# Layer 0 grouped RMS norm: the partition-sum matmul on split float32r operands, its scratch tiles, and the order of the norm against the other streams

A Trainium2 kernel in Tile, reviewed for correctness before it was run.

## The reference

~~~python
import math, functools
import jax, jax.numpy as jnp
from jax import lax
import numpy as np
D_MODEL = 1024
BATCH = 1
SEQ = 1024
DEPTH = 2
N_MIXERS = 3
CHUNK = 128
NORM_EPS = 1e-6
OUT_SCALE = 0.5
SSD_EXPAND = 2
SSD_DI = SSD_EXPAND * D_MODEL
SSD_HEADDIM = 64
SSD_HEADS = SSD_DI // SSD_HEADDIM
SSD_GROUPS = 8
SSD_STATE = 128
SSD_CONV = 4
SSD_CONV_DIM = SSD_DI + 2 * SSD_GROUPS * SSD_STATE
SSD_IN = SSD_DI + SSD_CONV_DIM + SSD_HEADS
DT_MIN = 0.001
DT_MAX = 0.1
RET_HEADS = 4
RET_DK = D_MODEL // RET_HEADS
RET_DV = 2 * RET_DK
RET_DVTOT = RET_HEADS * RET_DV
RET_THETA = 10000.0
RET_IN = 2 * RET_HEADS * RET_DK + 2 * RET_DVTOT
DSA_HEADS = 16
DSA_HEADDIM = 64
DSA_KV_HEADS = 4
DSA_GQA = DSA_HEADS // DSA_KV_HEADS
DSA_WIDTH = DSA_HEADS * DSA_HEADDIM
IDX_HEADS = 16
IDX_DIM = 64
TOPK_MAX = 256
Q_BLOCK = 128
ROPE_THETA = 500000.0
ROPE_FRACTION = 4
DSA_SPLITS = (DSA_WIDTH, DSA_KV_HEADS * DSA_HEADDIM, DSA_KV_HEADS * DSA_HEADDIM,
              DSA_WIDTH, IDX_HEADS * IDX_DIM, IDX_DIM, IDX_HEADS)
DSA_IN = sum(DSA_SPLITS)
kernel_name = "hybrid_ssd_retention_dsa_trunk"
def _rmsnorm(x, g):
    xf = x.astype(jnp.float32)
    y = xf * lax.rsqrt(jnp.mean(xf * xf, axis=-1, keepdims=True) + NORM_EPS)
    return (y * g.astype(jnp.float32)).astype(x.dtype)
def _rope(x, pos, inv_freq):
    half = inv_freq.shape[0]
    r = 2 * half
    ang = pos.astype(jnp.float32)[..., None] * inv_freq
    cos = jnp.cos(ang)[:, :, None, :]
    sin = jnp.sin(ang)[:, :, None, :]
    x1 = x[..., :half].astype(jnp.float32)
    x2 = x[..., half:r].astype(jnp.float32)
    rot = jnp.concatenate([x1 * cos - x2 * sin, x2 * cos + x1 * sin], axis=-1).astype(x.dtype)
    return jnp.concatenate([rot, x[..., r:]], axis=-1)
def _partial_inv_freq(head_dim):
    r = head_dim // ROPE_FRACTION
    return jnp.float32(ROPE_THETA) ** (-jnp.arange(0, r, 2, dtype=jnp.float32) / r)
def _split(t, sizes):
    idx = list(np.cumsum(sizes)[:-1])
    return jnp.split(t, idx, axis=-1)
def _causal_dwconv(x, w, b):
    c = x.shape[-1]
    y = lax.conv_general_dilated(x, w[:, None, :].astype(x.dtype), window_strides=(1,),
                                 padding=[(SSD_CONV - 1, 0)],
                                 dimension_numbers=("NWC", "WIO", "NWC"),
                                 feature_group_count=c)
    return y + b
def _ssd_chunked(xs, dt, bm, cm, a_log):
    f32 = jnp.float32
    b, L = xs.shape[:2]
    nc = L // CHUNK
    hpg = SSD_HEADS // SSD_GROUPS
    A = -jnp.exp(a_log.astype(f32))
    X = (xs * dt[..., None]).reshape(b, nc, CHUNK, SSD_GROUPS, hpg, SSD_HEADDIM)
    a = (dt * A).reshape(b, nc, CHUNK, SSD_GROUPS, hpg)
    bc = bm.reshape(b, nc, CHUNK, SSD_GROUPS, SSD_STATE)
    cc = cm.reshape(b, nc, CHUNK, SSD_GROUPS, SSD_STATE)
    a_cum = jnp.cumsum(a, axis=2)
    a_t = jnp.moveaxis(a_cum, 2, -1)
    causal = jnp.tril(jnp.ones((CHUNK, CHUNK), dtype=bool))
    decay = jnp.exp(jnp.where(causal, a_t[..., :, None] - a_t[..., None, :], -jnp.inf))
    cb = jnp.einsum("bclgn,bcsgn->bcgls", cc, bc)
    y_diag = jnp.einsum("bcgels,bcsgep->bclgep", cb[:, :, :, None] * decay, X)
    to_end = jnp.exp(a_cum[:, :, -1:] - a_cum)
    states = jnp.einsum("bclgn,bclgep->bcgepn", bc, X * to_end[..., None])
    chunk_decay = jnp.exp(a_cum[:, :, -1])
    def step(s, inp):
        st, dec = inp
        return dec[..., None, None] * s + st, s
    s0 = jnp.zeros((b, SSD_GROUPS, hpg, SSD_HEADDIM, SSD_STATE), f32)
    _, prev = lax.scan(step, s0, (jnp.moveaxis(states, 1, 0), jnp.moveaxis(chunk_decay, 1, 0)))
    y_off = jnp.einsum("bclgn,cbgepn->bclgep", cc, prev) * jnp.exp(a_cum)[..., None]
    return (y_diag + y_off).reshape(b, L, SSD_HEADS, SSD_HEADDIM)
def _ssd_mixer(h, w_in, conv_w, conv_b, dt_bias, a_log, d_skip, gnorm, w_out):
    f32 = jnp.float32
    b, L, _ = h.shape
    z, xbc, dt = _split(h @ w_in, (SSD_DI, SSD_CONV_DIM, SSD_HEADS))
    xbc = jax.nn.silu(_causal_dwconv(xbc, conv_w, conv_b))
    xs, bm, cm = _split(xbc.astype(f32), (SSD_DI, SSD_GROUPS * SSD_STATE, SSD_GROUPS * SSD_STATE))
    xs = xs.reshape(b, L, SSD_HEADS, SSD_HEADDIM)
    dt = jax.nn.softplus(dt.astype(f32) + dt_bias.astype(f32))
    y = _ssd_chunked(xs, dt, bm.reshape(b, L, SSD_GROUPS, SSD_STATE),
                     cm.reshape(b, L, SSD_GROUPS, SSD_STATE), a_log)
    y = y + d_skip.astype(f32)[:, None] * xs
    y = y.reshape(b, L, SSD_DI) * jax.nn.silu(z.astype(f32))
    y = _rmsnorm(y.reshape(b, L, SSD_GROUPS, SSD_DI // SSD_GROUPS),
                 gnorm.reshape(SSD_GROUPS, SSD_DI // SSD_GROUPS)).reshape(b, L, SSD_DI)
    return y.astype(h.dtype) @ w_out
def _retention_chunked(q, k, v):
    f32 = jnp.float32
    b, L = q.shape[:2]
    nc = L // CHUNK
    log_g = jnp.log1p(-jnp.exp2(-5.0 - jnp.arange(RET_HEADS, dtype=f32)))
    qc = q.astype(f32).reshape(b, nc, CHUNK, RET_HEADS, RET_DK)
    kc = k.astype(f32).reshape(b, nc, CHUNK, RET_HEADS, RET_DK)
    vc = v.astype(f32).reshape(b, nc, CHUNK, RET_HEADS, RET_DV)
    i = jnp.arange(CHUNK, dtype=f32)
    diff = i[:, None] - i[None, :]
    intra = jnp.where(diff >= 0, jnp.exp(jnp.maximum(diff, 0.0)[None] * log_g[:, None, None]), 0.0)
    scores = jnp.einsum("bclhd,bcshd->bchls", qc, kc) * intra
    o_intra = jnp.einsum("bchls,bcshe->bclhe", scores, vc)
    k_dec = kc * jnp.exp((CHUNK - 1 - i)[:, None] * log_g)[:, :, None]
    chunk_kv = jnp.einsum("bclhd,bclhe->bchde", k_dec, vc)
    chunk_decay = jnp.exp(CHUNK * log_g)
    def step(s, kv):
        return chunk_decay[:, None, None] * s + kv, s
    s0 = jnp.zeros((b, RET_HEADS, RET_DK, RET_DV), f32)
    _, prev = lax.scan(step, s0, jnp.moveaxis(chunk_kv, 1, 0))
    q_dec = qc * jnp.exp((i + 1.0)[:, None] * log_g)[:, :, None]
    o_cross = jnp.einsum("bclhd,cbhde->bclhe", q_dec, prev)
    return (o_intra + o_cross).reshape(b, L, RET_HEADS, RET_DV)
def _retention_mixer(h, positions, w_in, gnorm, w_out):
    f32 = jnp.float32
    b, L, _ = h.shape
    q, k, v, g = _split(h @ w_in, (RET_HEADS * RET_DK, RET_HEADS * RET_DK, RET_DVTOT, RET_DVTOT))
    inv = 1.0 / (jnp.float32(RET_THETA) ** jnp.linspace(0.0, 1.0, RET_DK // 2, dtype=f32))
    q = _rope(q.reshape(b, L, RET_HEADS, RET_DK), positions, inv)
    k = _rope(k.reshape(b, L, RET_HEADS, RET_DK), positions, inv) * (RET_DK ** -0.5)
    o = _retention_chunked(q, k, v.reshape(b, L, RET_HEADS, RET_DV))
    o = _rmsnorm(o, gnorm.reshape(RET_HEADS, RET_DV)).reshape(b, L, RET_DVTOT)
    o = o * jax.nn.silu(g.astype(f32))
    return o.astype(h.dtype) @ w_out
def _dsa_sparse_attention(q, k, v, qi, ki, wi, topk):
    f32 = jnp.float32
    L = q.shape[0]
    nb = L // Q_BLOCK
    key_pos = jnp.arange(L)
    kif = ki.astype(f32)
    def block(args):
        qb, qib, wb, j = args
        q_pos = j * Q_BLOCK + jnp.arange(Q_BLOCK)
        rel = jax.nn.relu(jnp.einsum("thd,sd->ths", qib.astype(f32), kif) * (IDX_DIM ** -0.5))
        score = jnp.einsum("th,ths->ts", wb.astype(f32), rel)
        score = jnp.where(key_pos[None, :] <= q_pos[:, None], score, -jnp.inf)
        _, sel = lax.top_k(score, topk)
        valid = sel <= q_pos[:, None]
        ks = k[sel].astype(f32)
        vs = v[sel].astype(f32)
        qg = qb.reshape(Q_BLOCK, DSA_KV_HEADS, DSA_GQA, DSA_HEADDIM).astype(f32)
        logits = jnp.einsum("tngd,tknd->tngk", qg, ks) * (DSA_HEADDIM ** -0.5)
        logits = jnp.where(valid[:, None, None, :], logits, -jnp.inf)
        p = jax.nn.softmax(logits, axis=-1)
        ob = jnp.einsum("tngk,tknd->tngd", p, vs)
        return ob.reshape(Q_BLOCK, DSA_HEADS, DSA_HEADDIM).astype(q.dtype)
    blocks = (q.reshape(nb, Q_BLOCK, DSA_HEADS, DSA_HEADDIM),
              qi.reshape(nb, Q_BLOCK, IDX_HEADS, IDX_DIM),
              wi.reshape(nb, Q_BLOCK, IDX_HEADS),
              jnp.arange(nb))
    return lax.map(block, blocks).reshape(L, DSA_HEADS, DSA_HEADDIM)
def _dsa_mixer(h, positions, w_in, idx_knorm, w_out):
    f32 = jnp.float32
    b, L, _ = h.shape
    q, k, v, g, qi, ki, wi = _split(h @ w_in, DSA_SPLITS)
    inv_a = _partial_inv_freq(DSA_HEADDIM)
    inv_i = _partial_inv_freq(IDX_DIM)
    q = _rope(q.reshape(b, L, DSA_HEADS, DSA_HEADDIM), positions, inv_a)
    k = _rope(k.reshape(b, L, DSA_KV_HEADS, DSA_HEADDIM), positions, inv_a)
    v = v.reshape(b, L, DSA_KV_HEADS, DSA_HEADDIM)
    qi = _rope(qi.reshape(b, L, IDX_HEADS, IDX_DIM), positions, inv_i)
    ki = _rope(_rmsnorm(ki, idx_knorm)[:, :, None, :], positions, inv_i)[:, :, 0, :]
    wi = wi * (IDX_HEADS ** -0.5)
    topk = min(TOPK_MAX, L // 4)
    o = jax.vmap(functools.partial(_dsa_sparse_attention, topk=topk))(q, k, v, qi, ki, wi)
    o = o.reshape(b, L, DSA_WIDTH).astype(f32) * jax.nn.silu(g.astype(f32))
    return o.astype(h.dtype) @ w_out
def _gain(key, n):
    return 1.0 + 0.02 * jax.random.normal(key, (n,), jnp.float32)
def _ssd_params(key, p):
    k = jax.random.split(key, 9)
    dt = jnp.exp(jax.random.uniform(k[3], (SSD_HEADS,), jnp.float32,
                                    minval=math.log(DT_MIN), maxval=math.log(DT_MAX)))
    return {
        p + "norm": _gain(k[0], D_MODEL),
        p + "w_in": jax.random.normal(k[1], (D_MODEL, SSD_IN), jnp.float32) * D_MODEL ** -0.5,
        p + "conv_w": jax.random.normal(k[2], (SSD_CONV, SSD_CONV_DIM), jnp.float32) * SSD_CONV ** -0.5,
        p + "conv_b": 0.02 * jax.random.normal(k[4], (SSD_CONV_DIM,), jnp.float32),
        p + "dt_bias": dt + jnp.log(-jnp.expm1(-dt)),
        p + "a_log": jnp.log(jax.random.uniform(k[5], (SSD_HEADS,), jnp.float32, minval=1.0, maxval=16.0)),
        p + "d_skip": _gain(k[6], SSD_HEADS),
        p + "gnorm": _gain(k[7], SSD_DI),
        p + "w_out": jax.random.normal(k[8], (SSD_DI, D_MODEL), jnp.float32) * SSD_DI ** -0.5 * OUT_SCALE,
    }
def _ret_params(key, p):
    k = jax.random.split(key, 4)
    return {
        p + "norm": _gain(k[0], D_MODEL),
        p + "w_in": jax.random.normal(k[1], (D_MODEL, RET_IN), jnp.float32) * D_MODEL ** -0.5,
        p + "gnorm": _gain(k[2], RET_DVTOT),
        p + "w_out": jax.random.normal(k[3], (RET_DVTOT, D_MODEL), jnp.float32) * RET_DVTOT ** -0.5 * OUT_SCALE,
    }
def _dsa_params(key, p):
    k = jax.random.split(key, 4)
    return {
        p + "norm": _gain(k[0], D_MODEL),
        p + "w_in": jax.random.normal(k[1], (D_MODEL, DSA_IN), jnp.float32) * D_MODEL ** -0.5,
        p + "idx_knorm": _gain(k[2], IDX_DIM),
        p + "w_out": jax.random.normal(k[3], (DSA_WIDTH, D_MODEL), jnp.float32) * DSA_WIDTH ** -0.5 * OUT_SCALE,
    }
def setup_inputs(seed: int = 0) -> dict:
    key = jax.random.key(seed)
    kx, k0, k1, k2, k3, kf = jax.random.split(key, 6)
    inputs = {
        "x": jax.random.normal(kx, (BATCH, SEQ, D_MODEL), jnp.float32),
        "positions": jnp.broadcast_to(jnp.arange(SEQ, dtype=jnp.int32), (BATCH, SEQ)),
    }
    inputs.update(_ssd_params(k0, "l0_"))
    inputs.update(_ret_params(k1, "l1_"))
    inputs.update(_dsa_params(k2, "l2_"))
    inputs.update(_ssd_params(k3, "l3_"))
    inputs["final_norm"] = _gain(kf, D_MODEL)
    return inputs
def reference(x, positions,
              l0_norm, l0_w_in, l0_conv_w, l0_conv_b, l0_dt_bias, l0_a_log, l0_d_skip, l0_gnorm, l0_w_out,
              l1_norm, l1_w_in, l1_gnorm, l1_w_out,
              l2_norm, l2_w_in, l2_idx_knorm, l2_w_out,
              l3_norm, l3_w_in, l3_conv_w, l3_conv_b, l3_dt_bias, l3_a_log, l3_d_skip, l3_gnorm, l3_w_out,
              final_norm):
    layer_params = [
        (l0_norm, (l0_w_in, l0_conv_w, l0_conv_b, l0_dt_bias, l0_a_log, l0_d_skip, l0_gnorm, l0_w_out)),
        (l1_norm, (l1_w_in, l1_gnorm, l1_w_out)),
        (l2_norm, (l2_w_in, l2_idx_knorm, l2_w_out)),
        (l3_norm, (l3_w_in, l3_conv_w, l3_conv_b, l3_dt_bias, l3_a_log, l3_d_skip, l3_gnorm, l3_w_out)),
    ]
    h = x
    for i in range(DEPTH):
        norm_g, p = layer_params[i]
        hn = _rmsnorm(h, norm_g)
        kind = i % N_MIXERS
        if kind == 0:
            y = _ssd_mixer(hn, *p)
        elif kind == 1:
            y = _retention_mixer(hn, positions, *p)
        else:
            y = _dsa_mixer(hn, positions, *p)
        h = h + y
    return _rmsnorm(h, final_norm)
_drawn_inputs = setup_inputs
def setup_inputs(seed=0):
    import zlib
    import numpy as np
    out = dict(_drawn_inputs(seed))
    spreads = {}
    factors = {'l0_norm': 3.88,
     'l0_conv_b': 3.863,
     'l0_d_skip': 8.0,
     'l0_gnorm': 5.79,
     'l1_norm': 5.175,
     'l1_gnorm': 8.0,
     'final_norm': 2.702}
    for name, (base, spread) in spreads.items():
        noise = np.random.default_rng([zlib.crc32(name.encode()), seed]).standard_normal(out[name].shape)
        drawn = base * np.exp(spread * noise) if base else spread * noise
        out[name] = __import__('jax').numpy.asarray(drawn.astype(out[name].dtype))
    for name, factor in factors.items():
        out[name] = (out[name] * factor).astype(out[name].dtype)
    return out
~~~

## The kernel before

This version passed the check below.

Parts that the change does not touch are left out, as marked.

~~~python
import math
from contextlib import ExitStack
from fractions import Fraction
import numpy as np
import concourse.bacc as bacc
import concourse.bass as bass
import concourse.tile as tile
from concourse import mybir
from concourse.bass_utils import run_bass_kernel_spmd
F32 = mybir.dt.float32
F32R = mybir.dt.float32r
I32 = mybir.dt.int32
AF = mybir.ActivationFunctionType
ALU = mybir.AluOpType
PSUM = bass.MemoryType.PSUM
DRAM = bass.MemoryType.DRAM
P = 128
T = 1024
D = 1024
KT = D // P
NC = T // P
HALF = 512
EPS = 1e-6
SSD_G = 8
SSD_H = 32
SSD_HD = 64
RH = 4
DV = 512
MAGIC = 12582912.0
RSQRT_SEED = float(0x5F3759DF)
VO = dict(n0=0, gn0=8, n1=24, gn1=32, fn=48, dsk=56, cw=72, dtb=232, alog=264)
NV = 296
CO = dict(ident=0, tri=128, rowq=256, rowk=288, inv=320)
NCONST = 321
SCRATCH = 1024
LINE = 2048
XS = 1152
PAD = 1952
RPAD = 2016
def two_pi_parts(bits, count):
    rest = Fraction(884279719003555, 140737488355328) + Fraction(
        2 * 0x11A62633145C07, 2 ** 106
    ) + Fraction(2 * 0x0, 1)
    parts = []
    for _ in range(count):
        e = 0
        while Fraction(2) ** e > rest:
            e -= 1
        while Fraction(2) ** (e + 1) <= rest:
            e += 1
        q = Fraction(2) ** (e - bits + 1)
        part = (rest // q) * q
        parts.append(part)
        rest -= part
    return parts
class Ctx:
    pass
def merge(*seqs):
    gens = [[iter(q[0]), q[1], 0, q[2] if len(q) > 2 else 0.5] for q in seqs]
    while gens:
        gens.sort(key=lambda e: (e[2] + e[3]) / e[1])
        e = gens[0]
        try:
            next(e[0])
            e[2] += 1
        except StopIteration:
            gens.pop(0)
def take(gen, n):
    for _ in range(n):
        if next(gen, StopIteration) is StopIteration:
            return
        yield
def urgent(tc, gen):
    while True:
        with tc.high_priority():
            if next(gen, StopIteration) is StopIteration:
                return
        yield
def chain(*gens):
    for g in gens:
        yield from g
def drain(gen):
    for _ in gen:
        pass
def split(nc, hi, lo, src):
    nc.scalar.copy(hi, src)
    nc.vector.tensor_tensor(lo, src, hi.bitcast(F32), ALU.subtract)
class WStream:
    def __init__(self, nc, cx, srcs, ahead, name, pools=None):
        self.nc, self.cx, self.srcs, self.ahead, self.name = nc, cx, srcs, ahead, name
        self.pools = pools or [(cx.gp, 2)]
        self.ring = [pl for pl, n in self.pools for _ in range(n)]
        self.ready, self.next = [], 0
    def prep(self):
        i = self.next
        if i >= len(self.srcs):
            return
        nc = self.nc
        raw = self.cx.gp.tile([P, 1024], F32, tag="raw", bufs=self.cx.rawb, name=f"{self.name}r{i}")
        nc.sync.dma_start(raw, self.srcs[i])
        pool = self.ring[i % len(self.ring)]
        n = self.ring.count(pool)
        hi = pool.tile([P, 1024], F32R, tag="whi", bufs=n, name=f"{self.name}h{i}")
        lo = pool.tile([P, 1024], F32R, tag="wlo", bufs=n, name=f"{self.name}l{i}")
        split(nc, hi, lo, raw)
        self.ready.append((hi, lo))
        self.next += 1
    def get(self):
        while len(self.ready) < 1 + self.ahead and self.next < len(self.srcs):
            self.prep()
        return self.ready.pop(0)
def mm3(nc, ps, ahi, alo, bhi, blo, first, last):
    nc.tensor.matmul(ps, ahi, bhi, start=first, stop=False)
    nc.tensor.matmul(ps, ahi, blo, start=False, stop=False)
    nc.tensor.matmul(ps, alo, bhi, start=False, stop=last)
class Layer0:
    def __init__(self, tc, cx):
# ... lines 118 to 121 left out
        self.ps = self.es.enter_context(tc.tile_pool(name="ps0", bufs=1, space=PSUM))
        self.sb = self.es.enter_context(tc.tile_pool(name="sb0", bufs=1, side="right"))
        self.ident = con[:, CO["ident"] : CO["ident"] + P]
        self.ones, self.ones_r = cx.ones, cx.ones_r
        self.tri = con[:, CO["tri"] : CO["tri"] + P]
        idx = {}
        for g in range(SSD_G):
            for j in range(2):
                idx[("z", g, j)] = 2 * g + j
                idx[("x", g, j)] = 16 + 2 * g + j
            idx[("B", g)] = 32 + g
            idx[("C", g)] = 40 + g
        self.steps = [[("B", 0), ("C", 0), ("x", 0, 0), ("x", 0, 1)]]
        for g in range(SSD_G):
            nxt = [("B", g + 1), ("C", g + 1), ("x", g + 1, 0), ("x", g + 1, 1)] if g + 1 < SSD_G else []
            self.steps.append(nxt + [("z", g, 0), ("z", g, 1)])
        seq = [s for st in self.steps for s in st]
        self.ws = WStream(nc, cx, [cx.w0[idx[s]] for s in seq], 1, "w0")
        self.S = [dict() for _ in range(SSD_G)]
        self.rstd = self.tile([P, T], "rstd", 1, "rstd0")
        self.dt_ps, self.first_banks = {}, []
    def tile(self, shape, tag, bufs, name):
        return self.sb.tile(shape, F32, tag=tag, bufs=bufs, name=name)
    def xtile(self, name):
        return self.cx.xs.tile([P, XS], F32, tag="xs", bufs=8, name=name)
    def load_x(self):
        nc, cx = self.nc, self.cx
        self.xr = [self.tile([P, T], "yT", 4, f"xr{k}") for k in range(4)]
        for i in range(2):
            t = self.tile([P, 2, T], "acb", 2, f"xr{4 + 2 * i}")
            self.xr += [t[:, 0, :], t[:, 1, :]]
        self.hh = [cx.act.tile([P, T], F32R, tag="act", bufs=16, name=f"hh{k}") for k in range(KT)]
        self.hl = [cx.act.tile([P, T], F32R, tag="act", bufs=16, name=f"hl{k}") for k in range(KT)]
    def split_x(self, h):
        nc, cx = self.nc, self.cx
        sl = slice(h * HALF, (h + 1) * HALF)
        if h == 0:
            self.wdt = self.tile([P, KT * SSD_H], "xdt", 2, "wdt")
# ... lines 160 to 172 left out
        for k in range(KT):
# ... lines 174 to 176 left out
            nc.vector.scalar_tensor_tensor(
                self.hl[k][:, sl], xs, gain, self.hh[k][:, sl].bitcast(F32), ALU.mult, ALU.subtract
            )
    def squares(self, h):
# ... lines 181 to 190 left out
    def stats(self, h):
        nc, cx = self.nc, self.cx
        sl = slice(h * HALF, (h + 1) * HALF)
        pst = self.ps.tile([P, HALF], F32, tag="pst", bufs=1, name=f"st{h}")
        nc.tensor.matmul(pst, self.ones, self.xr[0][:, sl], start=True, stop=True)
        nc.scalar.activation(self.rstd[:, sl], pst, AF.Ln, scale=1.0 / D, bias=cx.eps)
        nc.scalar.activation(self.rstd[:, sl], self.rstd[:, sl], AF.Exp, scale=-0.5)
    def project(self, w, h, name):
        pt = self.first_banks.pop(0) if self.first_banks else self.cx.mm_tile(name)
        sl = slice(h * HALF, (h + 1) * HALF)
        for k in range(KT):
            ks = slice(k * P, (k + 1) * P)
            mm3(self.nc, pt, w[0][:, ks], w[1][:, ks], self.hh[k][:, sl], self.hl[k][:, sl], k == 0, k == KT - 1)
        return pt
    def dt_project(self, h):
        nc = self.nc
        sl = slice(h * HALF, (h + 1) * HALF)
        pt = self.dt_ps[h] = self.ps.tile([P, HALF], F32, tag="py", bufs=2, name=f"dt{h}")
        for k in range(KT):
            q = k % 4
            nc.tensor.matmul(
                pt[32 * q : 32 * q + 32], self.wdt[:, k * SSD_H : (k + 1) * SSD_H], self.xr[k][:, sl],
                start=k < 4, stop=k >= 4,
            )
    def decay(self):
        nc, cx, vec, ident = self.nc, self.cx, self.cx.vec, self.ident
        W = NC * SSD_H
        dtP = self.tile([P, T], "eab", 2, "dtP")
# ... lines 219 to 221 left out
        pre = self.tile([P, NC, SSD_H], "tof", 2, "dtpre")
        for h in range(2):
            pt = cx.mm_tile(f"dtt{h}")
            for c in range(4):
                nc.tensor.transpose(
                    pt[:, c * P : (c + 1) * P], dtP[:, h * HALF + c * P : h * HALF + (c + 1) * P], ident
                )
# ... lines 229 to 236 left out
        small = lambda nm: self.tile([P, W], nm, 1, nm)
        temp = lambda tag, nm: self.tile([P, W], tag, 2, nm)
# ... lines 239 to 258 left out
        pc = cx.mm_tile("pcum")
        nc.tensor.matmul(pc[:, :W], self.tri, a, start=True, stop=True)
        pw = cx.mm_tile("ptot")
        nc.tensor.matmul(pw[:, :W], self.ones, a, start=True, stop=True)
        self.acum, self.cdb, self.wde, self.dth = small("acum"), small("cdb"), small("wde"), small("dth")
        nc.vector.tensor_copy(self.acum, pc[:, :W])
# ... lines 265 to 271 left out
        acT = self.tile([P, 2 * P], "tof", 2, "acT")
        for i in range(2):
            nc.tensor.transpose(ptt[:, i * P : (i + 1) * P], self.acum[:, i * P : (i + 1) * P], ident)
        nc.vector.tensor_copy(acT, ptt[:, : 2 * P])
        acd = cx.dram.tile([NC * SSD_H, P], F32, name="acd")
        for i in range(2):
            nc.sync.dma_start(acd[i * P : (i + 1) * P, :], acT[:, i * P : (i + 1) * P])
        self.acd = (acd.tensor, acd.offset)
        self.dsk2 = vec[:, VO["dsk"] : VO["dsk"] + 16]
        nc.vector.tensor_scalar(self.dsk2, self.dsk2, 0.5, None, ALU.mult)
        self.mask4 = self.tile([P, P], "mask4", 1, "mask4")
        nc.vector.tensor_scalar(self.mask4, self.tri, 0.25, None, ALU.mult)
        yield
    def conv_unit(self, s):
# ... lines 286 to 298 left out
        acc = self.tile([P, T], "acc", 2, f"acc{ci}")
# ... lines 300 to 307 left out
    def z_unit(self, s):
# ... lines 309 to 311 left out
        w = self.tile([P, T], "w", 2, f"w{g}_{j}")
        for h in range(2):
            pt = self.project(ws, h, f"z{g}_{j}_{h}")
            sl = slice(h * HALF, (h + 1) * HALF)
            th = self.tile([P, HALF], "th", 1, f"tz{g}{j}{h}")
# ... lines 317 to 320 left out
        self.S[g][("z", j)] = w
    def units(self, lst):
        for s in lst:
            if s[0] == "z":
# ... lines 325 to 327 left out
    def load_decay(self, g, q):
        nc, st = self.nc, self.S[g]
        tensor, off = self.acd
        acb = st["acb", q] = self.tile([P, 4, 4, P], "acb", 2, f"acb{g}_{q}")
        nc.sync.dma_start(
            acb.rearrange("p c h l -> p c (h l)"),
            bass.AP(
                tensor=tensor, offset=off + (q * 4 * SSD_H + g * 4) * P,
                ap=[[0, P], [SSD_H * P, 4], [1, 4 * P]],
            ),
        )
    def front_pe(self, g, v):
        nc, st, ident = self.nc, self.S[g], self.ident
        BT, CT, X = st[("B",)], st[("C",)], [st[("x", 0)], st[("x", 1)]]
        pa = self.ps.tile([P, 2, 512], F32, tag="pa", bufs=1, name=f"pa{g}_{v}")
        for i in range(2):
            cs = slice((2 * v + i) * P, (2 * v + i + 1) * P)
            for j in range(2):
                nc.tensor.transpose(pa[:, i, j * P : (j + 1) * P], X[j][:, cs], ident)
            nc.tensor.transpose(pa[:, i, 2 * P : 3 * P], BT[:, cs], ident)
            nc.tensor.matmul(pa[:, i, 3 * P :], BT[:, cs], CT[:, cs], start=True, stop=True)
        return pa
    def front(self, g, v, pa):
# ... lines 351 to 358 left out
        bn = self.tile([P, 2, P], "bn", 2, f"bn{g}_{v}")
        cp = nc.scalar.copy(bn[:, :n, :], pa[:, :n, 2 * P : 3 * P])
        xde = self.tile([P, 2, 256], "xde", 2, f"xde{g}_{v}")
        nc.vector.tensor_tensor(hv(xde, n), hv(pa, n), bc(self.wde, n), ALU.mult)
        xdt = self.tile([P, 2, 256], "xdt", 2, f"xdt{g}_{v}")
        nc.vector.tensor_tensor(hv(xdt, 2), hv(pa, 2), bc(self.dth, 2), ALU.mult)
        cbm = self.tile([P, 2, P], "cbm", 2, f"cbm{g}_{v}")
# ... lines 366 to 369 left out
        ce = self.tile([P, 2, 4, P], "eab", 2, f"ce{g}_{v}")
# ... lines 371 to 387 left out
    def visit(self, k):
        nc = self.nc
        g, v = divmod(k, NC // 2)
        nx = divmod(k + 1, NC // 2) if k + 1 < SSD_G * NC // 2 else None
        if v % 2 == 0 and k:
            gq, q = divmod(k // 2 + 1, 2)
            if gq < SSD_G:
                self.load_decay(gq, q)
        if v == 0:
            self.S[g]["yT"] = [self.tile([P, T], "yT", 4, f"yT{g}_{j}") for j in range(2)]
# ... lines 398 to 404 left out
        pst = self.ps.tile([P, 2, 256], F32, tag="pst", bufs=1, name=f"pst{g}_{v}")
        for i, c in enumerate(grow):
            nc.tensor.matmul(pst[:, i, :], bn[:, i, :], xde[:, i, :], start=True, stop=True)
        state = st.get("state")
        for i, c in enumerate(chunks):
            before[c] = state
            if c not in grow:
                break
            s2 = self.tile([P, 256], "S", 3, f"S{g}_{c}")
            if state is None:
                nc.vector.tensor_copy(s2, pst[:, i, :])
            else:
                col = c * SSD_H + g * 4
                cd = self.cdb[:, col : col + 4].unsqueeze(2).to_broadcast([P, 4, 64])
                nc.gpsimd.tensor_tensor(hv(s2), hv(state), cd, ALU.mult)
                nc.vector.tensor_tensor(s2, s2, pst[:, i, :], ALU.add)
            state = s2
        st["state"] = state
        pa = self.front_pe(*nx) if nx else None
        py = self.ps.tile([P, 2, 2, P], F32, tag="py", bufs=2, name=f"py{g}_{v}")
        for i, c in enumerate(chunks):
            s = before[c]
            for j in range(2):
                out = [py[64 * hh : 64 * hh + 64, j, i, :] for hh in range(2)]
                for hh in range(2):
                    h = 2 * j + hh
                    nc.tensor.matmul(
                        out[hh], xdt[:, i, h * 64 : (h + 1) * 64], m[:, i, h, :], start=True, stop=s is None
                    )
                if s is not None:
                    for hh in range(2):
                        h = 2 * j + hh
                        nc.tensor.matmul(
                            out[hh], s[:, h * 64 : (h + 1) * 64], ce[:, i, h, :], start=False, stop=True
                        )
        cs = slice(2 * v * P, (2 * v + 2) * P)
        for j in range(2):
            nc.vector.scalar_tensor_tensor(
                yT[j][:, cs], X[j][:, cs], self.dsk2[:, 2 * g + j : 2 * g + j + 1],
                py[:, j].rearrange("p c l -> p (c l)"), ALU.mult, ALU.add,
            )
        self.fr = self.front(*nx, pa) if nx else None
    def visits(self):
        for k in range(SSD_G * NC // 2):
            self.visit(k)
            yield
    def norm(self, g, lo, hi):
        nc, cx, st = self.nc, self.cx, self.S[g]
        yT, n, sl = st["yT"], hi - lo, slice(lo, hi)
        for j in range(2):
            nc.vector.tensor_tensor(yT[j][:, sl], yT[j][:, sl], st[("z", j)][:, sl], ALU.mult)
        yield
        sq = [self.tile([P, T], "acc", 2, f"nsq{g}_{j}_{lo}") for j in range(2)]
        for j in range(2):
            nc.scalar.activation(sq[j][:, :n], yT[j][:, sl], AF.Square)
        nc.gpsimd.tensor_tensor(sq[0][:, :n], sq[0][:, :n], sq[1][:, :n], ALU.add)
        yield
        rs = sq[1]
        for b in range(n // HALF):
            bs = slice(b * HALF, (b + 1) * HALF)
            pn = cx.mm_tile(f"pn{g}_{lo}_{b}")
            nc.tensor.matmul(pn, self.ones, sq[0][:, bs], start=True, stop=True)
            nc.scalar.activation(rs[:, bs], pn, AF.Ln, scale=1.0 / 256, bias=cx.eps4)
        nc.scalar.activation(rs[:, :n], rs[:, :n], AF.Exp, scale=-0.5)
        for j in range(2):
            gcol = VO["gn0"] + 2 * g + j
            nc.vector.scalar_tensor_tensor(
                yT[j][:, sl], yT[j][:, sl], cx.vec[:, gcol : gcol + 1], rs[:, :n], ALU.mult, ALU.mult
            )
            nc.sync.dma_start(cx.ysp[2 * g + j][:, sl], yT[j][:, sl])
        yield
    def run(self, tail, start):
        nc, cx = self.nc, self.cx
        self.load_x()
        self.split_x(0)
        self.dt_project(0)
        self.squares(0)
        first, second = self.units([("B", 0)]), self.units([("C", 0)])
        fb = self.ps.tile([P, 2, 512], F32, tag="pa", bufs=1, name="fb")
        self.first_banks = [fb[:, 0, :], fb[:, 1, :]]
        next(first)
        next(second)
        self.stats(0)
        self.split_x(1)
        self.dt_project(1)
        self.squares(1)
        next(first)
        next(second)
        self.stats(1)
        drain(first)
        drain(second)
        vs = self.visits()
        with self.tc.manual_schedule(engines={mybir.EngineType.PE}):
            u = chain(self.units(self.steps[0][2:]), self.units(self.steps[1]))
            dec = self.decay()
            for n in (2, 5, 1):
                drain(take(u, n))
                next(dec)
            drain(dec)
            for q in range(2):
                self.load_decay(0, q)
            drain(take(u, 3))
            self.fr = self.front(0, 0, self.front_pe(0, 0))
            for _ in range(2):
                drain(take(u, 2))
                drain(take(vs, 1))
            u = chain(u, self.units(self.steps[2]))
            for _ in range(2):
                drain(take(u, 2))
                drain(take(vs, 1))
            merge((self.norm(0, 0, T), 4, 1.0), (u, 9), (take(vs, 4), 4, 1.0))
            for g in range(2, SSD_G - 1):
                merge((self.norm(g - 1, 0, T), 4, 1.0), (self.units(self.steps[g + 1]), 12), (take(vs, 4), 4, 1.0))
            g = SSD_G - 1
            start()
            merge((self.norm(g - 1, 0, T), 4), (self.units(self.steps[g + 1]), 4), (take(vs, 2), 2, 1.0))
            nm = self.norm(g, 0, HALF)
            with self.tc.high_priority():
                drain(take(nm, 2))
            drain(take(tail, 2))
            with self.tc.high_priority():
                drain(nm)
            drain(take(vs, 1))
            drain(take(tail, 2))
            drain(vs)
            drain(take(tail, 1))
        merge((self.norm(g, HALF, T), 3), (tail, 1))
        self.es.close()
class OutProj:
    def __init__(self, tc, cx, wsrc, ysrc, name, slots, early, raw, evac, lead=1):
        self.raw = raw
        self.tc, self.cx, self.nc = tc, cx, tc.nc
        self.seq = [(0, d, i) for i in range(2) for d in range(lead)]
        self.seq += [(0, d, i) for d in range(lead, KT) for i in range(2)]
        self.seq += [(1, d, i) for d in range(KT) for i in range(2)]
        self.ws = WStream(tc.nc, cx, [wsrc[d][i] for _, d, i in self.seq], 1, name)
        self.ysrc, self.name, self.slots, self.early, self.evac = ysrc, name, slots, early, evac
        self.ys = {}
    def load(self, h, i, slots=None, raw=None):
        nc, cx = self.nc, self.cx
        if (h, i) in self.ys:
            return
        hs, ls = slots or [self.slots(i)] * 2
        rs = raw or self.raw(h)
        raw = rs[0].tile([P, 2, HALF], F32, tag=rs[1], bufs=rs[2], name=f"{self.name}yr{h}_{i}")
        for j in range(2):
            nc.sync.dma_start(raw[:, j, :], self.ysrc[2 * i + j][:, h * HALF : (h + 1) * HALF])
        hi = hs[0].tile([P, 2, HALF], F32R, tag=hs[1], bufs=hs[2], name=f"{self.name}yh{h}_{i}")
        lo = ls[0].tile([P, 2, HALF], F32R, tag=ls[1], bufs=ls[2], name=f"{self.name}yl{h}_{i}")
        split(nc, hi, lo, raw)
        self.ys[h, i] = (hi, lo)
    def gen(self):
        nc, cx = self.nc, self.cx
        pts = {}
        for h, d, i in self.seq:
            if i == 0:
                pts[d] = cx.mm_tile(f"{self.name}p{h}_{d}")
            pt = pts[d]
            w = self.ws.get()
            for kk in range(8):
                k = 8 * i + kk
                if kk % 2 == 0:
                    for a in range(k // 2, min(k // 2 + 2, 8)):
                        if h or a < 7 or k == 14:
                            self.load(h, a)
                hi, lo = self.ys[h, k // 2]
                ks = slice(kk * P, (kk + 1) * P)
                mm3(nc, pt, w[0][:, ks], w[1][:, ks], hi[:, k % 2, :], lo[:, k % 2, :], k == 0, k == 15)
            if i == 1:
                self.evac(h, d, pt)
                a = d - (KT - 1 - len(self.early))
                if h == 0 and 0 <= a < len(self.early):
                    self.load(1, a, self.early[a])
            yield
class Rope:
    def __init__(self, tc, cx, sb, tmp):
        self.nc, self.cx, self.tmp = tc.nc, cx, tmp
        self.cos = sb.tile([P, T], F32, name="cosT")
        self.sin = sb.tile([P, T], F32, name="sinT")
    def half(self, h):
        nc, cx = self.nc, self.cx
        sl = slice(h * HALF, (h + 1) * HALF)
        t1, t2 = [self.tmp.tile([P, 2, HALF], F32, tag="yraw", bufs=3, name=f"rp{i}_{h}") for i in range(2)]
# ... lines 588 to 617 left out
class Layer1:
    def __init__(self, tc, cx):
        self.tc, self.cx, self.nc = tc, cx, tc.nc
        self.ident = cx.con[:, CO["ident"] : CO["ident"] + P]
        self.ones = cx.ones
        self.tri = cx.con[:, CO["tri"] : CO["tri"] + P]
        self.h, self.acc = {}, {}
    def take_h(self, h, d, pt):
        nc, cx = self.nc, self.cx
        sl = slice(h * HALF, (h + 1) * HALF)
        res = cx.tp.tile([P, HALF], F32, tag="res", bufs=2, name=f"res{h}_{d}")
# ... lines 629 to 633 left out
        ht = pool.tile([P, 2, HALF], F32R, tag=tag, bufs=bufs, name=f"h1_{h}_{d}")
# ... lines 635 to 637 left out
        sq = cx.tp.tile([P, HALF], F32, tag="sq", bufs=2, name=f"hsq{h}_{d}")
        nc.scalar.activation(sq, res, AF.Square)
        if d:
            nc.vector.tensor_tensor(sq, sq, self.acc[h], ALU.add)
        self.acc[h] = sq
    def stats(self, h):
        nc, cx = self.nc, self.cx
        sl = slice(h * HALF, (h + 1) * HALF)
        rs = self.acc[h]
        pst = cx.mm_tile(f"hst{h}")
        nc.tensor.matmul(pst, self.ones, rs, start=True, stop=True)
        nc.scalar.activation(rs, pst, AF.Ln, scale=1.0 / D, bias=cx.eps)
        nc.scalar.activation(rs, rs, AF.Exp, scale=-0.5)
# ... lines 651 to 654 left out
        for i in range(4):
            nc.tensor.transpose(pt[:, i * P : (i + 1) * P], rs[:, i * P : (i + 1) * P], self.ident)
        nc.vector.tensor_copy(
            self.rnat[:, 4 * h : 4 * h + 4], pt.rearrange("p (i l) -> p i l", i=4)[:, :, 0]
        )
        yield
    def start(self):
        tc, cx = self.tc, self.cx
        self.es = ExitStack()
        self.ps = self.es.enter_context(tc.tile_pool(name="psL", bufs=1, space=PSUM))
        self.sb = self.es.enter_context(tc.tile_pool(name="sbL", bufs=1, reuse_waits="tile"))
        self.es.enter_context(tc.tile_pool(name="spad", bufs=1)).tile([P, 48], F32, name="spad")
        self.gB = self.es.enter_context(tc.tile_pool(name="gB", bufs=1, reuse_waits="tile"))
# ... lines 668 to 673 left out
    def tile(self, shape, tag, bufs, name, dt=F32):
        return self.sb.tile(shape, dt, tag=tag, bufs=bufs, name=name)
    def qk_unit(self, hd, which, dst):
        nc = self.nc
        w = [self.ws.get(), self.ws.get()]
        for h in range(2):
# ... lines 680 to 690 left out
            o = self.cx.xs.tile([P, 2, HALF], F32, tag="xs", bufs=8, name=f"{which}r{hd}_{h}")
            cos, sin = self.rope.cos[:, sl], self.rope.sin[:, sl]
            for j in range(2):
                t1 = self.cx.tp.tile([P, HALF], F32, tag="res", bufs=2, name=f"rt{which}{hd}{h}{j}")
# ... lines 695 to 711 left out
    def head(self, hd, tail=None):
        nc, cx = self.nc, self.cx
        Q, K, G, V = [], [], [], {}
# ... lines 715 to 717 left out
        for t in range(NC):
            for pt in self.block(ws, t, f"g{hd}_{t}"):
                if pt is not None:
                    sg = self.tile([P, DV], "sg", 9, f"sg{hd}_{t}")
# ... lines 722 to 725 left out
        def v_block(t):
            for pt in self.block(ws, t, f"v{hd}_{t}"):
                if pt is not None:
                    vh = self.tile([P, DV], "vh", 2, f"vh{hd}_{t}", F32R)
                    vl = self.tile([P, DV], "vl", 2, f"vl{hd}_{t}", F32R)
# ... lines 731 to 738 left out
        for c in range(NC):
# ... lines 740 to 746 left out
            if tail is not None and c >= NC - 2:
                drain(take(tail, 2))
            yield
    def front(self, hd, c, Q, K):
# ... lines 751 to 755 left out
        pk = self.ps.tile([P, 512], F32, tag="pk", bufs=1, name=f"pk{hd}_{c}")
        kn = None
        if c < NC - 1:
            for j in range(2):
                nc.tensor.transpose(pk[:, j * P : (j + 1) * P], kt[:, j, cs], ident)
        for j in range(2):
            nc.tensor.matmul(pk[:, 256:384], kt[:, j, cs], qt[:, j, cs], start=j == 0, stop=j == 1)
        if c < NC - 1:
            kh = self.tile([P, 256], "kh", 2, f"kh{hd}_{c}", F32R)
            kl = self.tile([P, 256], "kl", 2, f"kl{hd}_{c}", F32R)
# ... lines 766 to 768 left out
        sc = self.tile([P, P], "sc", 2, f"sc{hd}_{c}")
        nc.vector.scalar_tensor_tensor(sc, pk[:, 256:384], rowk, self.tri, ALU.mult, ALU.mult)
        sh = self.tile([P, P], "sh", 2, f"sh{hd}_{c}", F32R)
        sl = self.tile([P, P], "sl", 2, f"sl{hd}_{c}", F32R)
        split(nc, sh, sl, sc)
        qs = None
        if c:
            qh = self.tile([P, 2, P], "qh", 2, f"qh{hd}_{c}", F32R)
            ql = self.tile([P, 2, P], "ql", 2, f"ql{hd}_{c}", F32R)
            split(nc, qh, ql, qt[:, :, cs])
            qs = (qh, ql)
        return kn, (sh, sl), qs
    def back(self, hd, c, fr, V, G, st):
# ... lines 782 to 785 left out
        po = self.ps.tile([P, DV], F32, tag="po", bufs=1, name=f"po{hd}_{c}")
        mm3(nc, po, sc[0], sc[1], vh, vl, True, c == 0)
        if c:
            sh, sl = st["S"]
            for j in range(2):
                mm3(nc, po, qs[0][:, j, :], qs[1][:, j, :], sh[:, j, :], sl[:, j, :], False, j == 1)
        if c < NC - 1:
            pS = self.ps.tile([P, 2, DV], F32, tag="S", bufs=1, name=f"pS{hd}_{c}")
            for j in range(2):
                mm3(
                    nc, pS[:, j, :], kn[0][:, j * P : (j + 1) * P], kn[1][:, j * P : (j + 1) * P], vh, vl,
                    True, True,
                )
            sh = self.tile([P, 2, DV], "Sh", 1, f"Sh{hd}_{c}", F32R)
            sl = self.tile([P, 2, DV], "Sl", 1, f"Sl{hd}_{c}", F32R)
            if c == 0:
                sf = st["f"] = self.tile([P, 2, DV], "Sf", 1, f"Sf{hd}")
                nc.vector.tensor_copy(sf, pS)
            else:
                sf = st["f"]
                nc.vector.tensor_tensor(sf, sf, pS, ALU.add)
            split(nc, sh, sl, sf)
            st["S"] = (sh, sl)
        o2 = self.tile([P, DV], "o2", 2, f"o2_{hd}_{c}")
        one = lambda n, dt=F32: self.tile([P, 1], n, 2, f"{n}{hd}_{c}", dt)
        ss, hv, y, t, iv = one("ss"), one("hv"), one("y"), one("tt"), one("iv", I32)
        nc.scalar.activation(o2, po, AF.Square, scale=rowq, accum_out=ss)
        nc.vector.tensor_scalar(ss, ss, 1.0 / DV, EPS, ALU.mult, ALU.add)
# ... lines 814 to 821 left out
        pr = self.ps.tile([P, 4, P], F32, tag="pr", bufs=1, name=f"pr{hd}_{c}")
        for i in range(4):
            nc.tensor.transpose(pr[:, i, :], o2[:, i * P : (i + 1) * P], self.ident)
        oT = self.tile([P, 4, P], "oT", 2, f"oT{hd}_{c}")
        gn = cx.vec[:, VO["gn1"] + 4 * hd : VO["gn1"] + 4 * hd + 4]
# ... lines 827 to 829 left out
class Final:
    def __init__(self, tc, cx, sb, outT):
        self.nc, self.cx, self.sb, self.outT = tc.nc, cx, sb, outT
        self.acc, self.keep, self.last = {}, {}, {}
        self.ones = cx.ones
    def evac(self, h, d, pt):
        nc, cx = self.nc, self.cx
        sl = slice(h * HALF, (h + 1) * HALF)
        r = self.sb.tile([P, HALF], F32, tag="sg", bufs=9, name=f"h2_{h}_{d}")
        nc.sync.dma_start(r, cx.h1d[d][:, sl])
        nc.vector.tensor_tensor(r, r, pt, ALU.add)
        self.keep[h, d] = r
        sq = cx.tp.tile([P, HALF], F32, tag="sq", bufs=2, name=f"fsq{h}_{d}")
        nc.scalar.activation(sq, r, AF.Square)
        gain = cx.vec[:, VO["fn"] + d : VO["fn"] + d + 1]
        nc.scalar.activation(r, r, AF.Copy, scale=gain)
        if h and d == KT - 2:
            self.cx.tc.keep_in_program_order(
                nc.scalar.preload_act_table_set("natural_log_exp_and_others")
            )
        if d == KT - 1:
            self.last[h] = sq
            return
        if d:
            nc.vector.tensor_tensor(sq, sq, self.acc[h], ALU.add)
        self.acc[h] = sq
    def norm(self, h):
        nc, cx = self.nc, self.cx
        sl = slice(h * HALF, (h + 1) * HALF)
        pst = cx.mm_tile(f"fst{h}")
        nc.tensor.matmul(pst, self.ones, self.acc[h], start=True, stop=False)
        nc.tensor.matmul(pst, self.ones, self.last[h], start=False, stop=True)
        rs = cx.tp.tile([P, HALF], F32, tag="res", bufs=2, name=f"frs{h}")
        nc.scalar.activation(rs, pst, AF.Ln, scale=1.0 / D, bias=cx.eps)
        nc.scalar.activation(rs, rs, AF.Exp, scale=-0.5)
        for k in range(KT):
            r = self.keep[h, k]
            nc.vector.tensor_tensor(r, r, rs, ALU.mult)
            (nc.sync if k % 2 else nc.scalar).dma_start(self.outT[k][:, sl], r)
def body(tc, aps):
    nc = tc.nc
    cx = Ctx()
    cx.tc = tc
    cx.xT, cx.w0, cx.pos = aps["xT"], aps["w0"], aps["pos"]
    cx.wdt = aps["wdt"]
    cx.w1qk, cx.w1g, cx.w1v = aps["w1qk"], aps["w1g"], aps["w1v"]
    with ExitStack() as es:
        cpool = es.enter_context(tc.tile_pool(name="cpool", bufs=1))
        cx.gp = es.enter_context(tc.tile_pool(name="gp", bufs=1))
        cx.dram = es.enter_context(tc.tile_pool(name="dram", bufs=1, space=DRAM))
        cx.mm = es.enter_context(tc.tile_pool(name="mm", bufs=1, space=PSUM))
        cx.mm_tile = lambda name: cx.mm.tile([P, HALF], F32, tag="mm", bufs=3, name=name)
        cx.tp = es.enter_context(tc.tile_pool(name="tp", bufs=1))
        cx.rawb = 2
        cx.vec = cpool.tile([P, NV], F32, name="vec")
        cx.con = cpool.tile([P, NCONST], F32, name="con")
        nc.sync.dma_start(cx.vec, aps["vec"])
        cx.con_src = aps["con"]
        cx.ones_r = cpool.tile([P, P], F32R, name="ones_r")
        cx.ones = cx.ones_r.bitcast(F32)
        nc.gpsimd.memset(cx.ones, 1.0)
        cst = cpool.tile([P, 3], F32, name="cst")
        cpool.tile([P, PAD // 4], F32, name="pad")
        for i, (nm, v) in enumerate((("eps", EPS), ("eps4", 4 * EPS), ("halfpi", math.pi / 2))):
            nc.gpsimd.memset(cst[:, i : i + 1], v)
            setattr(cx, nm, cst[:, i : i + 1])
        cx.ysp = [cx.dram.tile([P, T], F32, name=f"ysp{k}") for k in range(16)]
        cx.osp = [cx.dram.tile([P, T], F32, name=f"osp{k}") for k in range(16)]
        cx.h1d = [cx.dram.tile([P, T], F32, name=f"h1d{k}") for k in range(KT)]
        rpad = es.enter_context(tc.tile_pool(name="rpad", bufs=1, side="right"))
        rpad.tile([P, RPAD // 4], F32, name="rpad")
        cx.xs = es.enter_context(tc.tile_pool(name="xs", bufs=1, side="right"))
        act_es = ExitStack()
        cx.act = act_es.enter_context(tc.tile_pool(name="actp", bufs=1))
        l0 = Layer0(tc, cx)
        l1 = Layer1(tc, cx)
        op0 = OutProj(tc, cx, aps["w0o"], cx.ysp, "o0", lambda i: (cx.act, "act", 16), [], lambda h: (l0.sb, "yT", 4), l1.take_h, 3)
        g0 = op0.gen()
        def start():
            slot = (cx.xs, "xs", 8)
            for i in range(2):
                op0.load(0, i, (slot, slot), (cx.gp, "raw", 2))
        l0.run(take(g0, 6), start)
        hpool = es.enter_context(tc.tile_pool(name="hp", bufs=1, side="right", reuse_waits="tile"))
        with tc.tile_pool(name="tmp0", bufs=1, side="right", reuse_waits="tile") as tmp:
            l1.hpool = hpool
            l1.rnat = hpool.tile([P, P], F32, name="rnat")
            l1.rope = rope = Rope(tc, cx, hpool, tmp)
            slot = (tmp, "early", 2)
            op0.early = [(slot, slot)]
            op0.raw = lambda h: (tmp, "yraw", 3)
            merge((take(g0, 7), 7), (rope.half(0), 3))
            drain(take(g0, 5))
            merge((take(g0, 4), 4), (l1.stats(0), 2))
            merge((take(g0, 6), 6), (rope.half(1), 3))
            drain(g0)
        act_es.close()
        l1.start()
        hd = l1.head(0)
        merge((take(hd, 3), 3), (l1.stats(1), 2))
        drain(hd)
        for i in range(1, RH - 1):
            drain(l1.head(i))
        fin = Final(tc, cx, l1.sb, aps["outT"])
        xs, h1, sg = (cx.xs, "xs", 8), (hpool, "h1", 12), (l1.sb, "Sf", 1)
        op1 = OutProj(
            tc, cx, aps["w1o"], cx.osp, "o1", lambda i: xs if i < 2 else h1,
            [(xs, (l1.sb, "Sh", 1)), (xs, (l1.sb, "Sl", 1))], lambda h: xs, fin.evac,
        )
        g1 = op1.gen()
        drain(l1.head(RH - 1, g1))
        drain(take(g1, 14))
        drain(take(g1, 2))
        fin.norm(0)
        drain(g1)
        fin.norm(1)
        l1.es.close()
def pack(i):
# ... lines 948 to 982 left out
    con[:, CO["ident"] : CO["ident"] + P] = np.eye(P)
    con[:, CO["tri"] : CO["tri"] + P] = np.triu(np.ones((P, P)))
    lg = np.log1p(-np.exp2(-5.0 - np.arange(RH))).astype(f).astype(np.float64)
    t = np.arange(T).reshape(NC, P).T
# ... lines 987 to 993 left out
def kernel(**inputs):
    arrays = pack(inputs)
    nc = bacc.Bacc("TRN2", target_bir_lowering=False, num_devices=1, dynamic_dma_scratch_size=SCRATCH)
    aps = {
        k: nc.dram_tensor(k, a.shape, mybir.dt.from_np(a.dtype), kind="ExternalInput").ap()
        for k, a in arrays.items()
    }
    aps["outT"] = nc.dram_tensor("outT", (KT, P, T), F32, kind="ExternalOutput").ap()
    with tile.TileContext(nc, schedule_with_timeline_sim=True) as tc:
        body(tc, aps)
    if not nc.is_finalized():
# ... lines 1005 to 1009 left out
~~~

## The change

The group norm of layer 0 sums squares over partitions with a ones matmul. For groups 0 to 6 the change replaces the fp32 operand by a float32r high part and remainder, multiplied by a float32r ones matrix and accumulated in one PSUM bank. The two parts reuse the `w` slots, which the norm has just finished reading as the gate. The norm is also started earlier in the steady-state merges, and the pad shrinks to pay for the new constant.

~~~diff
--- before.py
+++ after.py
@@ -34,9 +34,9 @@
 NCONST = 321
 SCRATCH = 1024
 LINE = 2048
 XS = 1152
-PAD = 1952
+PAD = 1440
 RPAD = 2016
 def two_pi_parts(bits, count):
     rest = Fraction(884279719003555, 140737488355328) + Fraction(
         2 * 0x11A62633145C07, 2 ** 106
@@ -457,14 +457,20 @@
         sq = [self.tile([P, T], "acc", 2, f"nsq{g}_{j}_{lo}") for j in range(2)]
         for j in range(2):
             nc.scalar.activation(sq[j][:, :n], yT[j][:, sl], AF.Square)
         nc.gpsimd.tensor_tensor(sq[0][:, :n], sq[0][:, :n], sq[1][:, :n], ALU.add)
+        parts = [(self.ones, sq[0])]
+        if g < SSD_G - 1:
+            hl = [self.sb.tile([P, T], F32R, tag="w", bufs=2, name=f"n{i}_{g}") for i in range(2)]
+            split(nc, *hl, sq[0])
+            parts = [(cx.ones_x, t) for t in hl]
         yield
         rs = sq[1]
         for b in range(n // HALF):
             bs = slice(b * HALF, (b + 1) * HALF)
             pn = cx.mm_tile(f"pn{g}_{lo}_{b}")
-            nc.tensor.matmul(pn, self.ones, sq[0][:, bs], start=True, stop=True)
+            for i, (one, t) in enumerate(parts):
+                nc.tensor.matmul(pn, one, t[:, bs], start=i == 0, stop=i == len(parts) - 1)
             nc.scalar.activation(rs[:, bs], pn, AF.Ln, scale=1.0 / 256, bias=cx.eps4)
         nc.scalar.activation(rs[:, :n], rs[:, :n], AF.Exp, scale=-0.5)
         for j in range(2):
             gcol = VO["gn0"] + 2 * g + j
@@ -511,11 +517,11 @@
             u = chain(u, self.units(self.steps[2]))
             for _ in range(2):
                 drain(take(u, 2))
                 drain(take(vs, 1))
-            merge((self.norm(0, 0, T), 4, 1.0), (u, 9), (take(vs, 4), 4, 1.0))
+            merge((self.norm(0, 0, T), 4), (u, 9), (take(vs, 4), 4, 1.0))
             for g in range(2, SSD_G - 1):
-                merge((self.norm(g - 1, 0, T), 4, 1.0), (self.units(self.steps[g + 1]), 12), (take(vs, 4), 4, 1.0))
+                merge((self.norm(g - 1, 0, T), 4), (self.units(self.steps[g + 1]), 12), (take(vs, 4), 4, 1.0))
             g = SSD_G - 1
             start()
             merge((self.norm(g - 1, 0, T), 4), (self.units(self.steps[g + 1]), 4), (take(vs, 2), 2, 1.0))
             nm = self.norm(g, 0, HALF)
@@ -887,8 +893,10 @@
         cx.con_src = aps["con"]
         cx.ones_r = cpool.tile([P, P], F32R, name="ones_r")
         cx.ones = cx.ones_r.bitcast(F32)
         nc.gpsimd.memset(cx.ones, 1.0)
+        cx.ones_x = cpool.tile([P, P], F32R, name="ones_x")
+        nc.vector.tensor_copy(cx.ones_x, cx.ones)
         cst = cpool.tile([P, 3], F32, name="cst")
         cpool.tile([P, PAD // 4], F32, name="pad")
         for i, (nm, v) in enumerate((("eps", EPS), ("eps4", 4 * EPS), ("halfpi", math.pi / 2))):
             nc.gpsimd.memset(cst[:, i : i + 1], v)
~~~

## The check

The check is the build for the chip, then a run in the instruction-level simulator with its race detector on. The run must end, and the outputs must be finite and agree with the reference within bounds. The ways it can end:

A. it passes
B. a data race: two accesses to the same memory (SBUF, PSUM or DRAM) that nothing orders, a PSUM bank conflict among them
C. a semaphore race: a wait that different increments can meet, or an increment or clear that is not ordered with a wait and can change what the wait sees
D. deadlock or hang: instructions wait on each other for ever, whether the build finds the cycle, the simulator stops, or the run times out
E. NaN or inf turns up in an output or on the way
F. wrong values: finite, but they differ from the reference by more than the check allows
G. a read of memory that was never written or still holds another tile's data, or an access out of bounds
H. the build refuses the kernel: no space, an operand or instruction that the hardware rules do not allow, or a check of the builder such as low-precision accumulation
I. the chip stops the program with an error

## The review, before the run

**Slots of tag `w`: the highest risk.** The tag has two slots (`w = self.tile([P, T], "w", 2, ...)`). Until now it held only the gates z(g,0) and z(g,1). The change adds two tiles per norm: `self.sb.tile([P, T], F32R, tag="w", bufs=2, ...)`. Slots go out in code order of first writes. The plan therefore needs each norm's pair to be written after its own gates are read and before the next group's gate is first written.

`merge` picks the lowest `(count + offset) / weight`. The norm's three stages have keys 0.125 (gate multiply), 0.375 (squares, split) and 0.625 (`pn`).

- First merge, `(u, 9)`: 16 yields minus 15 taken, plus 12, minus 4, leaves nine. z(1,0) is the sixth call, key 5.5/9 = 0.611. The split at 0.375 comes first, so this is safe. z(1,0) waits only for `pn` at 0.625, and three `mm` banks suffice.
- Loop merges, weight 12: z(g,0) starts at 8.5/12 = 0.708, after the split and after `pn`. Safe.
- Last merge, unchanged: `merge((self.norm(g - 1, 0, T), 4), (self.units(self.steps[g + 1]), 4), ...)`. `steps[8]` holds only z(7,0) and z(7,1), and norm(6) satisfies `g < SSD_G - 1`.

In the last merge both sequences have weight 4 and offset 0.5, so their keys tie:

1. Norm call 1 runs (0.125), and its key becomes 0.375.
2. Units call 1 runs (0.125), and its key becomes 0.375. The sort has now put units ahead of norm in the list.
3. At 0.375 against 0.375 the sort is stable, so units call 2 runs. By now z(7,0) has been written, whether its evacuation comes before or after the yield.
4. Norm call 2 runs and writes hi and lo.

The order of first writes is z(6,0), z(6,1), z(7,0), hi(6), lo(6), z(7,1). z(7,0) and hi(6) take the two slots that the gate multiply frees. lo(6) then needs one of them back:

- hi(6) is last read by the b=1 `pn` matmul. That matmul follows the b=0 matmul on lo(6) in PE code order, and PE is under `manual_schedule`. So hi(6) cannot be freed before lo(6) is written.
- z(7,0) is last read by `norm(g, HALF, T)`, which needs `yT` of group 7's last visits. Their matmuls stand behind norm(6)'s `pn` on PE, and that `pn` needs lo(6).

Both releases wait on lo(6), so this is a cycle. Before the change norm(6) took nothing from `w`, so the tie was harmless. This is the place that deserves the least trust.

**Tag `acc`.** `sq[0]` is now freed by the split instead of by PE, which loosens the tag. Where the 0.375 tie in the loop puts x(g+1,0) first, only that unit's first half comes ahead, and its `acc` tile is written after both `sq` tiles. That tile then waits for `sq[0]`, which the split frees before `pn`, so there is no cycle.

**PSUM.** `start=i == 0, stop=i == len(parts) - 1` forms one group per `pn` tile, each in its own bank. The Trainium skill's PSUM page says a group's first matmul must clear the bank's written bits, and this one does.

**Space.** `ones_x` costs 128 × 4 = 512 bytes per partition, and `PAD` falls by 1952 − 1440 = 512. Balanced.

**Operands and dtypes.** `ones_x` is written as float32r by `tensor_copy`, and hi and lo by `split`, the form used elsewhere. Both matmul operands are float32r. Group 7 keeps fp32 on both sides.

**Shapes and unwritten data.** Groups 0 to 6 are always called with `(0, T)`, so splitting the whole of `sq[0]` reads only written columns.

**Ordering.** Tile derives all semaphores from tile accesses, and no manual semaphore is added.

**Numerics.** Hi plus remainder times 1.0 in fp32 accumulation stays close to the fp32 sum.

Chances: A 9%, B 1%, C 1%, D 83%, E 1%, F 1%, G 1%, H 3%, I 0%.

Forecast: D.

## The result

The version deadlocked.

~~~text
DeadlockException: Deadlock detected!
Tile res0_2_5807 (needed by I-5808, InstDMACopy from kernel.py::635) is waiting for a slot of tag 'res' of pool 'tp' (bufs=2); all of that tag's slots are held by res0_0_5696, res0_1_5759.
Tile n1_6_5262 (needed by I-5264, InstTensorTensor from kernel.py::87) is waiting for a slot of tag 'w' of pool 'sb0' (bufs=2); all of that tag's slots are held by n0_6_5261, w7_0_5197.
Tile o0r3_5615 (needed by I-5616, InstDMACopy from kernel.py::100) is waiting for a slot of tag 'raw' of pool 'gp' (bufs=2); all of that tag's slots are held by o0r1_5466, o0r2_5518.
Tile o0h1_5468 (needed by I-5470, InstTensorCopy from kernel.py::86) is waiting for a slot of tag 'whi' of pool 'gp' (bufs=2); all of that tag's slots are held by o0h0_5462, w0h47_5193.
Tile o0yr0_2_5478 (needed by I-5479, InstDMACopy from kernel.py::557) is waiting for a slot of tag 'yT' of pool 'sb0' (bufs=4); all of that tag's slots are held by yT6_0_4628, yT6_1_4629, yT7_0_5267, yT7_1_5268.
If the tiles on a line above must be live at the same time, raise bufs= for their tag or give some of them another tag.
  line 1010, in kernel: with tile.TileContext(nc, schedule_with_timeline_sim=True) as tc:
~~~

## The repair

A later version passed the same check. Against the failing version:

~~~diff
--- before.py
+++ after.py
@@ -453,19 +453,19 @@
         yT, n, sl = st["yT"], hi - lo, slice(lo, hi)
         for j in range(2):
             nc.vector.tensor_tensor(yT[j][:, sl], yT[j][:, sl], st[("z", j)][:, sl], ALU.mult)
         yield
         sq = [self.tile([P, T], "acc", 2, f"nsq{g}_{j}_{lo}") for j in range(2)]
         for j in range(2):
             nc.scalar.activation(sq[j][:, :n], yT[j][:, sl], AF.Square)
         nc.gpsimd.tensor_tensor(sq[0][:, :n], sq[0][:, :n], sq[1][:, :n], ALU.add)
         parts = [(self.ones, sq[0])]
-        if g < SSD_G - 1:
+        if g < SSD_G - 2:
             hl = [self.sb.tile([P, T], F32R, tag="w", bufs=2, name=f"n{i}_{g}") for i in range(2)]
             split(nc, *hl, sq[0])
             parts = [(cx.ones_x, t) for t in hl]
         yield
         rs = sq[1]
         for b in range(n // HALF):
             bs = slice(b * HALF, (b + 1) * HALF)
             pn = cx.mm_tile(f"pn{g}_{lo}_{b}")
             for i, (one, t) in enumerate(parts):
~~~

## Why

**The fault.** `norm(6)` takes two tiles from tag `w` at a point where z(7,0) already holds one of the tag's two slots. The lines are `hl = [self.sb.tile([P, T], F32R, tag="w", bufs=2, name=f"n{i}_{g}") for i in range(2)]` under `if g < SSD_G - 1:`, together with the unchanged last merge, `merge((self.norm(g - 1, 0, T), 4), (self.units(self.steps[g + 1]), 4), (take(vs, 2), 2, 1.0))`. There `g` is 7, so the norm is `norm(6)`, and the guard admits it.

**Code order.** `merge` sorts stably by `(e[2] + e[3]) / e[1]`. The norm and the units both have weight 4 and offset 0.5, so they tie:

1. Norm call 1 (0.125): the gate multiplies, the last reads of z(6,0) and z(6,1).
2. Units calls 1 and 2 (0.125, then 0.375, where units stands first in the list): z(7,0), tile `w7_0`.
3. Norm call 2 (0.375): `split` writes hi (`n0_6`), then lo (`n1_6`).
4. A visit (0.5), then norm call 3 (0.625): the `pn` matmuls, in the order b=0 hi, b=0 lo, b=1 hi, b=1 lo.
5. Units call 3 (0.625): z(7,1). The later visits of group 7 and both halves of `norm(7)` follow.

The two freed slots go to `w7_0` and `n0_6`, and `n1_6` finds none. The tool says so: "all of that tag's slots are held by n0_6_5261, w7_0_5197".

**The cycle.**
- The waiter is `n1_6`, written at step 3.
- Holder `n0_6` is written just before it. Its last reader, the b=1 hi matmul, stands behind the b=0 lo matmul on PE, and that one reads `n1_6`.
- Holder `w7_0` is written before both. Its last reader is the gate multiply of `norm(7, HALF, T)`, which needs the last two visits. Their PE work stands behind the same `pn` matmuls.

So `n1_6` waits for two releases that each wait for `n1_6`.

**The other four lines** of the message fit a PE stopped at `pn`. For example, `w0h47` is the last of 48 weights (4 + 7×6 + 2), that of z(7,1), whose projection comes after `pn`. `yT6_0` and `yT6_1` wait for `norm(6)` to finish. The repair leaves those tags alone, and the check then passes.

**The repair.** The single changed line is `if g < SSD_G - 2:`. `norm(6)` goes back to `parts = [(self.ones, sq[0])]` and takes nothing from `w`, so z(7,0) and z(7,1) get the slots of group 6's gates. The tie remains but has nothing to starve. This removes the cycle rather than hiding it. The price is that group 6 keeps the plain fp32 matmul.

Groups 0 to 5 keep the split. In the loop merges it comes at key 0.375, against 8.5/12 = 0.708 for the next z unit. The `ones_x` tile, `PAD` and the dropped `1.0` offsets are untouched and have no part in the fault.

**Not settled.** The body of `z_unit` is largely left out, so which of its two calls first wrote `w7_0` is not shown; either comes before `n0_6`. That `manual_schedule` keeps PE in code order is read from its name and agrees with the message. Whether another merge order would also pass is not run.

## On a chip

This build yields no program to run: the tool message shows the exception raised at `with tile.TileContext(nc, schedule_with_timeline_sim=True) as tc:`. The circular wait lies in the code and is not an artefact of the checker: if such waits were emitted, they would be the unsatisfiable set of dependencies that the Trainium skill's page "Debugging Trainium Hangs" lists as a cause of kernel hangs.

## The review in hindsight

The review was right, and the tool named the same waiter and the same two holders. The deciding step was to compute the merge keys for the last, unchanged merge separately instead of carrying over the result for the loop merges: "At 0.375 against 0.375 the sort is stable, so units call 2 runs." From that it listed the first writes as z(6,0), z(6,1), z(7,0), hi(6), lo(6), z(7,1). It then asked of each holder who reads it last and what stands before that reader on PE.

It also checked that `norm(6)` satisfies `g < SSD_G - 1`, which is the bound the repair moved. One link was taken without proof: that `manual_schedule` fixes PE to code order. No printed line defines it, though the message agrees with it. No real flaw showed up.

## What to carry to other kernels

When a stage begins to borrow slots of an existing tag, list the first writes of that tag in code order at every call site, including merges the change does not touch. The first and last trips of a software pipeline often use other weights and unit lists than the steady state, and here `steps[8]` holds only z(7,0) and z(7,1), so z(7,0) was first written ahead of the norm's pair. For each holder, find its last reader and see whether that reader depends on the waiter, for example by standing behind the waiter's consumer on an engine kept in order. If two tiles of a pair must be live together and their tag has only two slots, check that no other tile of that tag is first written ahead of either of them and then holds its slot until after the pair is used.
